# Two-layer transformer with convolution, memory attention and causal attention, transposed activations

A Trainium2 kernel in Tile, and a series of changes to it. Each change is traced through the code, then its result is given.

The kernel keeps the activations `x` transposed in SBUF as eight tiles of 128 features by 256 positions, and streams the packed weights from DRAM in chunks of 2048 columns through three `raw` slots. Most weights are split on ScalarE and VectorE into a high part `wh` and a low part `wl`, and TensorE adds the partial products in PSUM under the tags `mm` (four banks), `aux` (two) and `sc` (two). The feed-forward blocks `a`, `b`, `c` and `d` share the one `hs` slot with `hc`, which carries the convolution and memory data between blocks. Semaphores follow from the recorded reads and writes of each tile. On top of them, `in_order`, `behind` and `tc.issue_after` add pure issue-order edges on single engines.

## The inputs

The reference program's inputs, by name, type and shape:

~~~text
x: float32 [1, 256, 1024]
mem: float32 [1, 256, 1024]
positions: int32 [1, 256]
ffn1_norm_g: float32 [2, 1024]
ffn1_w_gate: float32 [2, 1024, 2816]
ffn1_w_up: float32 [2, 1024, 2816]
ffn1_w_down: float32 [2, 2816, 1024]
mix_norm_g: float32 [2, 1024]
mem_norm_g: float32 [2, 1024]
w_mem_kv: float32 [2, 1024, 512]
mem_q_norm_g: float32 [2, 64]
mem_k_norm_g: float32 [2, 64]
w_o: float32 [2, 1024, 1024]
ffn2_norm_g: float32 [2, 1024]
ffn2_w_gate: float32 [2, 1024, 2816]
ffn2_w_up: float32 [2, 1024, 2816]
ffn2_w_down: float32 [2, 2816, 1024]
a_w_in: float32 [1, 1024, 1792]
a_dw_kernel: float32 [1, 31, 1, 768]
a_dw_bias: float32 [1, 768]
a_ln_g: float32 [1, 768]
a_ln_b: float32 [1, 768]
kv_norm_g: float32 [1024]
w_kv: float32 [1024, 1536]
k_norm_g: float32 [64]
b_w_in: float32 [1, 1024, 1024]
b_q_norm_g: float32 [1, 64]
~~~

## The kernel

This version passes the check below. Parts that the changes do not touch are left out, as marked.

~~~python
from contextlib import ExitStack
import numpy as np
import concourse.bass as bass
import concourse.tile as tile
from concourse import mybir
from concourse._compat import with_exitstack
F32 = mybir.dt.float32
F32R = mybir.dt.float32r
BF16 = mybir.dt.bfloat16
I32 = mybir.dt.int32
AF = mybir.ActivationFunctionType
ALU = mybir.AluOpType
AX = mybir.AxisListType
P = 128
DM = 1024
KD = DM // P
SEQ = 256
NT = SEQ // P
DFF = 2816
KF = DFF // P
HD = 64
MEM_HEADS = 4
MW = MEM_HEADS * HD
PW = DM - MW
BH = PW // HD
NPAIR = BH // 2
CC = PW // P
TAPS = 31
PAD = TAPS - 1
ROT = 16
HALF = ROT // 2
EPS = 1e-6
SCALE = HD ** -0.5
CH = 2048
HC = 1024
NB = 2 * MW
WARM = 12
MASKED = 1e30
SPLIT_CHUNKS = 2
DVE_TAPS = (14, 31, 0, 31, 18)
POOL_TAPS = (17, 0, 31, 0, 13)
HALF_CH = P // 2
SHIFTS = (TAPS + 1) // 2
PADH = PAD // 2
MEM_AT = 9
FIRST_CAT = 3
TURN_AT = 2
SLACK = 64
HOMES = {"ahs": 64, "bhs": 64, "chs": 64, "dhs": 64, "my0": 192, "by0": 192, "ay0": 128, "cat0": 128, "cat1": 128}
Q_AT = 6
CNR_AT = 4
INV_FREQ = [float.fromhex(h) for h in (
    "0x1.0000000000000p+0", "0x1.8d27600000000p-3", "0x1.3411900000000p-5", "0x1.ddee9e0000000p-8",
    "0x1.72ba420000000p-10", "0x1.1f91f00000000p-12", "0x1.be21880000000p-15", "0x1.5a0f4e0000000p-17")]
TWO_PI = 6.283185307179586
# ... lines 56 to 58 left out
ROUND = 12582912.0
V_FFN1, V_MIX, V_MEM, V_FFN2, V_KV = 0, 16, 32, 48, 64
V_TAP = 72
V_CB = V_TAP + CC * TAPS
V_LG = V_CB + CC
V_LB = V_LG + CC
V_PP = V_LB + CC
V_PB = V_PP + 4 * SHIFTS
NV = V_PB + 2
G_MQ, G_MK, G_K, G_Q = 0, 2, 4, 5
NG = 6
C_ID, C_MASK, C_FREQ = 0, P, 2 * P
NCONST = 2 * P + HALF
@with_exitstack
def tile_kernel(ctx: ExitStack, tc: tile.TileContext, w, xT, memT, pos, vec, hg, const, out):
    nc = tc.nc
    yp = ctx.enter_context(tc.tile_pool(name="yp", bufs=2))
    cp = ctx.enter_context(tc.tile_pool(name="cp", bufs=1))
    wp = ctx.enter_context(tc.tile_pool(name="wp", bufs=3))
    tp = ctx.enter_context(tc.tile_pool(name="tp", bufs=2))
    op = ctx.enter_context(tc.tile_pool(name="op", bufs=4))
    hp_ = ctx.enter_context(tc.tile_pool(name="hp", bufs=1))
    ps = ctx.enter_context(tc.tile_pool(name="ps", bufs=2, space=bass.MemoryType.PSUM))
    cst = cp.tile([P, NCONST], F32, name="cst")
    vt = cp.tile([P, NV], F32, name="vt")
    gt = cp.tile([P, NG * HD], F32, name="gt")
    pt = cp.tile([P, NT], I32, name="pt")
    x = cp.tile([P, KD, SEQ], F32, name="x")
    mT = cp.tile([P, KD, SEQ], F32, name="mT", tag="t8k")
    ident = cst[:, C_ID:C_ID + P]
    busy = cp.tile([P, 512], BF16, name="busy")
    nc.vector.memset(busy, 1.0)
    pw = ps.tile([P, 512], F32, name="pw", tag="sc", bufs=2)
    for i in range(WARM):
        nc.tensor.matmul(pw, busy[:, :P], busy, start=True, stop=True)
    onec = cp.tile([P, 1], F32, name="onec")
    nc.vector.memset(onec, 1.0 / DM)
    warm = cp.tile([P, 1], F32, name="warm")
    nc.scalar.dma_start(vt[:, :V_TAP], vec[:, :V_TAP])
    raw0 = wp.tile([P, CH], F32, name="raw0", tag="raw", bufs=3)
    q = HC // 2
    for tiles, cols in ((slice(0, 1), slice(0, q)), (slice(1, 2), slice(q, HC)), (slice(2, 4), slice(HC, CH)),
                        (slice(4, KD), None)):
        nc.sync.dma_start(x[:, tiles], xT[:, tiles])
        if cols is not None:
            nc.sync.dma_start(raw0[:, cols], w[0][:, cols])
    nc.scalar.activation(warm, onec, AF.Silu)
    onel = cp.tile([P, 1], F32, name="onel")
    nc.vector.memset(onel, 1.0 / PW)
    onem = cp.tile([P, P], F32, name="onem")
    nc.vector.memset(onem, 1.0 / PW)
    mhalf = cp.tile([P, 16], F32, name="mhalf")
    nc.vector.memset(mhalf, -0.5)
    state = {"flip": False, "chunk": 0, "half": 0, "raw": None, "order": "", "last": {}}
    def behind(i, other):
        tc.add_manual_dep(i.ins, other.ins.name,
                          mybir.DependencyInfo(mybir.DependencyClass.NoSync, mybir.DependencyReason.DATA),
                          reason="issue order")
    def in_order(engine, i):
        last = state["last"].get(engine)
        if engine in state["order"] and last is not None:
            behind(i, last)
        state["last"][engine] = i
        return i
    def tables(func):
        behind(nc.scalar.activation(warm, onec, func), state["func"])
    def mmul(*a, **k):
        return in_order("P", nc.tensor.matmul(*a, **k))
    def transp(*a, **k):
        in_order("P", nc.tensor.transpose(*a, **k))
    def load_chunk(n):
        if n == 0:
            return raw0
        raw = wp.tile([P, CH], F32, name=f"raw{n}", tag="raw", bufs=3)
        if n < 3:
            nc.sync.dma_start(raw[:, :HC], w[n][:, :HC])
            state["sync"] = nc.sync.dma_start(raw[:, HC:], w[n][:, HC:])
        else:
            state["sync"] = nc.sync.dma_start(raw, w[n])
        return raw
    def raw_chunk():
        assert state["half"] == 0
        state["chunk"] += 1
        return load_chunk(state["chunk"] - 1)
    def half_hi():
        n, h = state["chunk"], state["half"]
        if h == 0:
            state["raw"] = load_chunk(n)
        raw = state["raw"][:, h * HC:(h + 1) * HC]
        wh = op.tile([P, HC], F32R, name=f"wh{n}_{h}", tag="wh", bufs=4)
        wl = op.tile([P, HC], F32R, name=f"wl{n}_{h}", tag="wl", bufs=4)
        state["chunk"], state["half"] = (n, 1) if h == 0 else (n + 1, 0)
        q = HC // 2 if n < 2 else HC
        parts = [slice(c, c + q) for c in range(0, HC, q)]
        def hi(s):
            state["act"] = nc.scalar.activation(wh[:, s], raw[:, s], AF.Copy)
            return state["act"]
        def lo(s):
            state["dve"] = nc.vector.tensor_tensor(wl[:, s], raw[:, s], wh[:, s].bitcast(F32), op=ALU.subtract)
            return state["dve"]
        return wh, wl, parts, hi, lo
    def half_chunk():
        wh, wl, parts, hi, lo = half_hi()
        for s in parts:
            hi(s)
            lo(s)
        return wh, wl
    def tiles_of(n_half):
        for n in range(n_half):
            wh, wl = half_chunk()
            for i in range(8):
                yield wh[:, i * P:(i + 1) * P], wl[:, i * P:(i + 1) * P]
    def mm3(o, wt, y, k, first, last, **kw):
        h, l = wt
        i = mmul(o, h, y[:, k, 0], start=first, stop=False, **kw)
        mmul(o, h, y[:, k, 1], start=False, stop=False, **kw)
        mmul(o, l, y[:, k, 0], start=False, stop=last, **kw)
        return i
    def mm_run(jobs, y, low_first=False):
        passes = []
        for o, wt, k in jobs:
            passes.append((o, wt[0], y[:, k].rearrange("p a s -> p (a s)")))
        for o, wt, k in jobs:
            passes.append((o[:, :SEQ], wt[1], y[:, k, 0]))
        return passes[len(jobs):] + passes[:len(jobs)] if low_first else passes
    def mm_passes(passes, first=True, last=True):
        for i, (o, w_, y_) in enumerate(passes):
            mmul(o, w_, y_, start=first and i == 0, stop=last and i == len(passes) - 1, skip_group_check=True)
    def next_turn():
        state["flip"] = not state["flip"]
        return not state["flip"]
    def mm_group(o, y):
        for k, wt in enumerate(tiles_of(1)):
            mm3(o[:, :SEQ], wt, y, k, k == 0, k == KD - 1)
    def mm_group2(o, y):
        mm_passes(mm_run([(o, wt, k) for k, wt in enumerate(tiles_of(1))], y, next_turn()))
    def both_halves(name, o, tag):
        c = tp.tile([P, SEQ], F32, name=name + "c", tag="cvq")
        nc.scalar.activation(c, o[:, SEQ:], AF.Copy)
        a = tp.tile([P, SEQ], F32, name=name, tag=tag)
        nc.vector.tensor_tensor(a, o[:, :SEQ], c, op=ALU.add)
        return a
    def mm3_tok(o, wh, wl, y, t, k, c, first, last):
        s = slice(t * P, (t + 1) * P)
        mmul(o, y[:, k, 0, s], wh[:, c], start=first, stop=False)
        mmul(o, y[:, k, 0, s], wl[:, c], start=False, stop=False)
        mmul(o, y[:, k, 1, s], wh[:, c], start=False, stop=last)
    def psum(name, tag="mm", bufs=4):
        return ps.tile([P, 512], F32, name=name, tag=tag, bufs=bufs)
    def at_home(t, name):
        a = HOMES.get(name, 0) // 4
        return t[:, a:a + t.shape[1] - SLACK].rearrange("p (k a s) -> p k a s", a=2, s=SEQ)
    def y_tiles(name):
        return at_home(yp.tile([P, KD * 2 * SEQ + SLACK], F32R, name=name, tag="y"), name)
    def y_both(name):
        whole = at_home(yp.tile([P, KD * 2 * SEQ + SLACK], F32, name=name + "w", tag="y"), name)
        return y_tiles(name), whole[:, :, 0]
    def scaled_split(y, src, k, g, on_dve=False):
        if isinstance(y, tuple):
            y, yw = y
            if on_dve:
                nc.vector.tensor_scalar(yw[:, k], src, vt[:, g + k:g + k + 1], None, op0=ALU.mult)
                nc.scalar.activation(y[:, k, 0], src, AF.Copy, scale=vt[:, g + k:g + k + 1])
            else:
                nc.scalar.activation(yw[:, k], src, AF.Copy, scale=vt[:, g + k:g + k + 1])
                nc.scalar.activation(y[:, k, 0], yw[:, k], AF.Copy)
            nc.vector.tensor_tensor(y[:, k, 1], yw[:, k], y[:, k, 0].bitcast(F32), op=ALU.subtract)
            return
        yh, yl = y[:, :, 0], y[:, :, 1]
        if on_dve:
            nc.vector.tensor_scalar(yh[:, k], src, vt[:, g + k:g + k + 1], None, op0=ALU.mult)
        else:
            nc.scalar.activation(yh[:, k], src, AF.Copy, scale=vt[:, g + k:g + k + 1])
        nc.vector.scalar_tensor_tensor(yl[:, k], src, vt[:, g + k:g + k + 1], yh[:, k].bitcast(F32),
                                       op0=ALU.mult, op1=ALU.subtract)
    def square_sum(name, acc, src, first, adder=nc.gpsimd):
        if first:
            nc.scalar.activation(acc, src, AF.Square)
        else:
            sq = tp.tile([P, SEQ], F32, name=name, tag="sq")
            nc.scalar.activation(sq, src, AF.Square)
            adder.tensor_tensor(acc, acc, sq, op=ALU.add)
    def mean_cols(name, acc):
        pr = psum(name + "p", "aux", 2)
        for i in range(NT):
            mmul(pr[:, i:i + 1], acc[:, i * P:(i + 1) * P], onec, start=True, stop=True)
        v = tp.tile([P, NT], F32, name=name + "v", tag="rv")
        nc.vector.tensor_scalar(v, pr[:, :NT], EPS, None, op0=ALU.add)
        state["stat"] = state["last"]["P"]
        return v
    def rstd_cols(name, acc):
        v = mean_cols(name, acc)
        r = tp.tile([P, NT], F32, name=name, tag="rc", bufs=3)
        nc.gpsimd.tensor_tensor(r, v, mhalf[:, :NT], op=ALU.pow)
        return r
    def query_eps(name, v):
        e = cp.tile([P, NT], F32, name=name, tag="qe")
        nc.vector.tensor_scalar(e, v, HD * EPS, None, op0=ALU.mult)
        return e
    def bcast_rows(name, r):
        pb = psum(name + "p", "aux", 2)
        for i in range(NT):
            transp(pb[:, i * P:(i + 1) * P], r[:, i:i + 1].to_broadcast([P, P]), ident)
        state["rows"] = state["last"]["P"]
        rb = tp.tile([P, SEQ], F32, name=name, tag="rb")
        nc.vector.tensor_copy(rb, pb[:, :SEQ])
        return rb
    def norm_stats(name, acc):
        r = rstd_cols(name + "r", acc)
        return r, bcast_rows(name + "b", r)
    def new_acc(name):
        return tp.tile([P, SEQ], F32, name=name, tag="acc")
    def ffn(name, y, acc, nexts, store=False, both=False, hook=None, after=None, hook_down=None, rb=None):
        hs = at_home(hp_.tile([P, KF * 2 * SEQ + SLACK], F32R, name=name + "hs", tag="hs"), name + "hs")
        first = acc is None
        for j in range(KF):
            if hook and j > 1:
                with tc.issue_after(state["act"].ins), tc.issue_after(state["dve"].ins), \
                        tc.issue_after(state["sync"].ins):
                    hook(j)
            if first and j == 0:
                four = [psum(f"{name}{'gu'[i % 2]}{i // 2}") for i in range(4)]
                it = tiles_of(4)
                for k in range(KD):
                    wts = [next(it) for _ in four]
                    for o, wt in zip(four, wts):
                        mm_passes(mm_run([(o, wt, k)], y)[:1], k == 0, False)
                    for o, wt in zip(four, wts):
                        mm_passes(mm_run([(o, wt, k)], y)[1:], False, k == KD - 1)
                acc = new_acc(name + "acc0")
                nc.scalar.dma_start(cst, const)
                sq = cp.tile([P, KD, SEQ], F32, name="sq0", tag="kv")
                for k in range(KD):
                    nc.scalar.activation(sq[:, k], x[:, k], AF.Square)
                n = KD
                while n > 1:
                    n //= 2
# ... lines 296 to 298 left out
                    if n == KD // 2:
                        behind(add, state["dve"])
            if first and j < 2:
                pg, pu = four[2 * j:2 * j + 2]
            else:
                at = ("sc", 2) if first and j == 2 else ()
                pg, pu = psum(f"{name}g{j}", *at), psum(f"{name}u{j}", *at)
                if j == 0:
# ... lines 307 to 312 left out
                else:
                    mm_group2(pg, y)
                    mm_group2(pu, y)
            if rb is None:
                _, rb = norm_stats(name + "n", acc)
            g = both_halves(f"{name}gs{j}", pg, "g")
            nc.vector.tensor_tensor(g, g, rb, op=ALU.mult)
            s = tp.tile([P, SEQ], F32, name=f"{name}s{j}", tag="s")
            state["func"] = nc.scalar.activation(s, g, AF.Silu)
            h = both_halves(f"{name}h{j}", pu, "h")
            nc.vector.tensor_tensor(h, h, s, op=ALU.mult)
            nc.scalar.activation(hs[:, j, 0], h, AF.Copy)
            nc.vector.tensor_tensor(hs[:, j, 1], h, hs[:, j, 0].bitcast(F32), op=ALU.subtract)
        if after:
            tables(after)
        ys = [(y_both if both else y_tiles)(f"{name}y{i}") for i in range(len(nexts))]
        acc = new_acc(name + "acc")
        it = tiles_of(KD * KF // 8)
        for m in range(KD):
            po = psum(f"{name}o{m}")
            if hook_down:
                with tc.issue_after(state["act"].ins):
                    hook_down(m)
            both_sums = m < KD - 1
            if both_sums:
                lead = -m * KF % 8
                cuts = [0] * (lead > 0) + list(range(lead, KF, 8)) + [KF]
                for a, b in zip(cuts, cuts[1:]):
                    jobs = [(po, next(it), k) for k in range(a, b)]
# ... lines 342 to 348 left out
            else:
                d = tp.tile([P, SEQ], F32, name=f"{name}d{m}", tag="g")
# ... lines 351 to 363 left out
    def heads_norm(name, t, n):
        sq = tp.tile([P, MW], F32, name=name + "q", tag="sq")
        nc.scalar.activation(sq[:, :n * HD], t, AF.Square)
        ms = tp.tile([P, 4], F32, name=name + "m", tag="ms")
        nc.vector.tensor_reduce(ms[:, :n], sq[:, :n * HD].rearrange("p (h d) -> p h d", d=HD), axis=AX.X, op=ALU.add)
        return ms
    def rope(name, q3, t):
        n = q3.shape[1]
        a = tp.tile([P, 4, ROT], F32, name=name + "a", tag="ra")
        b = tp.tile([P, 4, ROT], F32, name=name + "b", tag="rbb")
        nc.vector.tensor_tensor(a[:, :n], q3[:, :, :ROT], cosT[:, t, None, :].to_broadcast([P, n, ROT]), op=ALU.mult)
        nc.vector.tensor_tensor(b[:, :n, :HALF], q3[:, :, HALF:ROT],
                                sinT[:, t, None, :HALF].to_broadcast([P, n, HALF]), op=ALU.mult)
        nc.vector.tensor_tensor(b[:, :n, HALF:], q3[:, :, :HALF],
                                sinT[:, t, None, HALF:].to_broadcast([P, n, HALF]), op=ALU.mult)
        nc.vector.tensor_tensor(q3[:, :, :ROT], a[:, :n], b[:, :n], op=ALU.add)
    def gain_b(g, n):
        return gt[:, None, g * HD:(g + 1) * HD].to_broadcast([P, n, HD])
    def to_heads_T(name, src, dst, pair0, t, tag="aux"):
        pp = psum(name, tag, 2)
        for i in range(2):
            transp(pp[:, i * P:(i + 1) * P], src[:, i * P:(i + 1) * P], ident)
        nc.scalar.activation(dst[:, pair0:pair0 + 2, t * P:(t + 1) * P],
                             pp[:, :2 * P].rearrange("p (a b) -> p a b", a=2), AF.Copy)
    def proj(name, y, *uses):
        os_ = [psum(f"{name}{t}") for t in range(NT)]
        n = MW * len(uses)
        if isinstance(y, tuple):
            raw = raw_chunk()
            for k in range(KD):
                for t in range(NT):
                    mmul(os_[t][:, :n], y[1][:, k, t * P:(t + 1) * P], raw[:, k * n:(k + 1) * n],
                         start=k == 0, stop=k == KD - 1)
        else:
            per = HC // n
            for k0 in range(0, KD, per):
                wh, wl = half_chunk()
                for t in range(NT):
                    for i in range(per):
                        k = k0 + i
                        mm3_tok(os_[t][:, :n], wh, wl, y, t, k, slice(i * n, (i + 1) * n), k == 0, k == KD - 1)
        for t in range(NT):
            for i, use in enumerate(uses):
                use(t, os_[t][:, i * MW:(i + 1) * MW])
    def keys(name, r, g, dst, pair0, rot, defer=None):
        def use(t, o):
            tt = tp.tile([P, MW], F32, name=f"{name}t{t}", tag="tok")
            nc.scalar.activation(tt, o, AF.Copy, scale=r[:, t:t + 1])
            ms = heads_norm(f"{name}s{t}", tt, 4)
            v = tp.tile([P, 4], F32, name=f"{name}v{t}", tag="hv")
            nc.vector.tensor_scalar(v, ms, 1.0 / HD, EPS, op0=ALU.mult, op1=ALU.add)
            rk = tp.tile([P, 4], F32, name=f"{name}r{t}", tag="hr")
            nc.gpsimd.tensor_tensor(rk, v, mhalf[:, :4], op=ALU.pow)
            t3 = tt.rearrange("p (h d) -> p h d", d=HD)
            nc.vector.tensor_tensor(t3, t3, rk[:, :, None].to_broadcast([P, 4, HD]), op=ALU.mult)
            nc.gpsimd.tensor_tensor(t3, t3, gain_b(g, 4), op=ALU.mult)
            if rot:
                rope(f"{name}o{t}", t3, t)
            def turn():
                to_heads_T(f"{name}p{t}", tt, dst, pair0, t)
            if defer is None:
                turn()
            else:
                defer.append(turn)
        return use
    def values(name, r, dst, col0):
        def use(t, o):
            nc.scalar.activation(dst[:, t, col0:col0 + MW], o, AF.Copy, scale=r[:, t:t + 1])
        return use
    def queries(name, e, g, dst, pair0, rot, scaler, defer=None):
        def use(t, o):
            ms = heads_norm(f"{name}s{t}", o, 4)
            qg = tp.tile([P, MW], F32, name=f"{name}t{t}", tag="tok")
            q3 = qg.rearrange("p (h d) -> p h d", d=HD)
            nc.vector.tensor_tensor(q3, o.rearrange("p (h d) -> p h d", d=HD), gain_b(g, 4), op=ALU.mult)
            v = tp.tile([P, 4], F32, name=f"{name}v{t}", tag="hv")
            nc.vector.tensor_scalar(v, ms, e[:, t:t + 1], None, op0=ALU.add)
            c = tp.tile([P, 4], F32, name=f"{name}c{t}", tag="hr")
# ... lines 442 to 445 left out
            def turn():
                to_heads_T(f"{name}p{t}", qg, dst, pair0, t, "aux" if defer is None else "sc")
# ... lines 448 to 452 left out
    def attend_pair(name, qT, kT, v, vcol0, pair, causal, tag, done, o_tag=("mm", 4)):
        hs = [slice(e * HD, (e + 1) * HD) for e in range(2)]
        S = [psum(f"{name}s{e}", *(("mm", 4) if tag == "mm" else ("sc", 2))) for e in range(2)]
# ... lines 456 to 470 left out
        nb = [tp.tile([P, NT], F32, name=f"{name}n{e}", tag="nb", bufs=4) for e in range(2)]
# ... lines 472 to 479 left out
        pr = [tp.tile([P, 512], F32, name=f"{name}p{e}", tag="pr", bufs=4) for e in range(2)]
        sm = [tp.tile([P, NT], F32, name=f"{name}u{e}", tag="sm", bufs=4) for e in range(2)]
# ... lines 482 to 487 left out
        for e in range(2):
            rs = tp.tile([P, NT], F32, name=f"{name}rs{e}", tag="rs", bufs=4)
# ... lines 490 to 503 left out
        pT = [tp.tile([P, 512], F32, name=f"{name}t{e}", tag="pT") for e in range(2)]
# ... lines 505 to 522 left out
    def to_cat(cat, kc):
        def done(o):
            state["func"] = in_order("A", nc.scalar.activation(cat[:, kc, 0], o, AF.Copy))
            in_order("V", nc.vector.tensor_tensor(cat[:, kc, 1], o, cat[:, kc, 0].bitcast(F32), op=ALU.subtract))
        return done
    def to_whole(dst, i):
        def done(o):
            in_order("A", nc.scalar.activation(dst[:, i], o, AF.Copy))
        return done
    def go(head, n):
        for _ in range(n):
            next(head)
    def mem_prep(layer):
        y = y_tiles(f"my{layer}")
        for k in range(KD):
            scaled_split(y, mT[:, k], k, V_MEM + layer * KD)
        return y
    def mem_kv(layer, y, rm):
        kT = cp.tile([P, 2, SEQ], F32, name=f"mk{layer}", tag="mk")
        v = cp.tile([P, NT, MW], F32, name=f"mv{layer}", tag="mv")
        proj(f"mkv{layer}", y, keys(f"mk{layer}", rm, G_MK + layer, kT, 0, False), values(f"mv{layer}", rm, v, 0))
        return kT, v
# ... lines 545 to 559 left out
    def out_sums(name):
        o = []
        for m in range(0, KD, 2):
            po = psum(f"{name}o{m}")
            o += [po[:, :SEQ], po[:, SEQ:]]
            yield o
    def out_first(i, m):
        if m % 2:
            behind(i, state["first"])
        else:
            state["first"] = i
    def out_end(m, o, ys, acc, g, name):
        nc.vector.tensor_tensor(x[:, m], o[m], x[:, m], op=ALU.add)
        scaled_split(ys, x[:, m], m, g)
        square_sum(f"{name}q{m}", acc, x[:, m], m == 0)
# ... lines 575 to 595 left out
    def prepare(j):
# ... lines 597 to 607 left out
        nc.sync.dma_start(gt, hg)
        nc.sync.dma_start(mT, memT)
        nc.vector.tensor_copy(identb, ident)
        nc.vector.tensor_tensor(ident2, ident[:, :HALF_CH], ident[:, HALF_CH:], op=ALU.add)
        nc.vector.tensor_copy(maskb, cst[:, C_MASK:C_MASK + P])
        for g, n in ((G_MQ, 2), (G_Q, 1)):
            gn = gt[:, g * HD:(g + n) * HD]
            nc.vector.tensor_scalar(gn, gn, -1.0, None, op0=ALU.mult)
        posf = cp.tile([P, NT], F32, name="posf")
        nc.vector.tensor_copy(posf, pt)
        ang = cp.tile([P, NT, HALF], F32, name="ang")
        for i in range(NT):
            nc.vector.tensor_scalar(ang[:, i], cst[:, C_FREQ:C_FREQ + HALF], posf[:, i:i + 1], None, op0=ALU.mult)
        for shift, dst in ((0.25, cosT), (0.0, sinT)):
            kk = tp.tile([P, NT, HALF], F32, name="kk", tag="kk")
            nc.vector.tensor_scalar(kk, ang, 1.0 / TWO_PI, shift, op0=ALU.mult, op1=ALU.add)
            nc.vector.tensor_scalar(kk, kk, ROUND, ROUND, op0=ALU.add, op1=ALU.subtract)
            rr = tp.tile([P, NT, HALF], F32, name="rr", tag="rr")
# ... lines 626 to 636 left out
    macc = tp.tile([P, SEQ], F32, name="macc", tag="macc", bufs=1)
    def square_tiles():
        sq = cp.tile([P, KD, SEQ], F32, name="sqm", tag="kv")
        for k in range(KD):
            nc.scalar.activation(sq[:, k], mT[:, k], AF.Square)
        n = KD
        while n > 1:
            n //= 2
            nc.vector.tensor_tensor(macc if n == 1 else sq[:, :n].rearrange("p k s -> p (k s)"),
                                    sq[:, :n].rearrange("p k s -> p (k s)"),
                                    sq[:, n:2 * n].rearrange("p k s -> p (k s)"), op=ALU.add)
    identb = cp.tile([P, P], BF16, name="identb")
    maskb = cp.tile([P, P], BF16, name="maskb")
    cosT = cp.tile([P, NT, ROT], F32, name="cosT")
    sinT = cp.tile([P, NT, ROT], F32, name="sinT")
    rm = cp.tile([P, NT], F32, name="rm")
    diag = cp.tile([P, 2, SHIFTS, P], F32, name="diag", tag="kv")
    ident2 = cp.tile([P, HALF_CH], F32, name="ident2")
    def diagonals(m):
        for i in range(m * 4 * SHIFTS // KD, (m + 1) * 4 * SHIFTS // KD):
            g, s, p = i // (2 * SHIFTS), i // 2 % SHIFTS, i % 2
            nc.scalar.activation(diag[:, g, s, p * HALF_CH:(p + 1) * HALF_CH], ident2, AF.Copy,
                                 scale=vt[:, V_PP + i:V_PP + i + 1])
    (y,), acc = ffn("a", y, None, (V_MIX,), both=True, hook=prepare, after=AF.Sigmoid, hook_down=diagonals)
    hc = hp_.tile([P, KF * 2 * SEQ + SLACK], F32, name="hc", tag="hs")
    hp = hc[:, :CC * (PAD + SEQ)].rearrange("p (c s) -> p c s", c=CC)
    whole = hc[:, CC * (PAD + SEQ):CC * (PAD + SEQ) + 2 * SEQ].rearrange("p (i s) -> p i s", i=2)
    cv = hc[:, KF * SEQ:KF * SEQ + CC * SEQ].rearrange("p (c s) -> p c s", c=CC)
    my1 = hc[:, (KF + CC) * SEQ:(KF + CC + KD) * SEQ].rearrange("p (k s) -> p k s", k=KD)
    nc.gpsimd.memset(hp[:, :, :PAD], 0.0)
    acc_p = [psum("cvp0", "aux", 2), psum("cvp1", "sc", 2)]
    hq = hp[:, CC - 1].rearrange("p (g s) -> p g s", g=2)
    nc.gpsimd.memset(hq[:, 1, :PADH], 0.0)
    tap = [[vt[:, V_TAP + c * TAPS + i:V_TAP + c * TAPS + i + 1] for i in range(TAPS)] for c in range(CC)]
    bias = [vt[:, V_CB + c:V_CB + c + 1] for c in range(CC)]
    rr = {}
    def whole_group(o, raw, i, ks):
        for k in ks:
            mmul(o[:, :SEQ], raw[:, (i * KD + k) * P:(i * KD + k + 1) * P], y[1][:, k], start=k == 0, stop=k == KD - 1)
    def glu_in(c):
        pa, pg = psum(f"ca{c}"), psum(f"cg{c}")
        if c == 0:
            state["order"] = "P"
            wts = [list(tiles_of(1)) for _ in range(2)]
            for k in range(KD - 1):
# ... lines 682 to 689 left out
            r = tp.tile([P, NT], F32, name="cnr", tag="rc", bufs=3)
# ... lines 691 to 701 left out
        else:
            raw = raw_chunk()
            whole_group(pa, raw, 0, range(KD))
            whole_group(pg, raw, 1, range(KD))
        glu_out(c, pa, pg)
    def glu_out(c, pa, pg):
        with tc.high_priority():
            g = tp.tile([P, SEQ], F32, name=f"cgs{c}", tag="g")
            nc.vector.tensor_tensor(g, pg[:, :SEQ], rr["b"], op=ALU.mult)
            s = tp.tile([P, SEQ], F32, name=f"cs{c}", tag="s")
            state["func"] = nc.scalar.activation(s, g, AF.Sigmoid)
            a = tp.tile([P, SEQ], F32, name=f"cas{c}", tag="h")
# ... lines 714 to 723 left out
    def win(c, i):
        return hp[:, c, i:i + SEQ]
    def conv(c):
        nd, np_ = DVE_TAPS[c], POOL_TAPS[c]
        bi = bias[c]
        if np_:
            nc.scalar.activation(cv[:, c], win(c, nd), AF.Identity, scale=tap[c][nd], bias=bias[c])
            for i in range(nd + 1, nd + np_):
                q = tp.tile([P, SEQ], F32, name=f"cq{c}_{i}", tag="cvq")
# ... lines 733 to 735 left out
        if nd:
            o = acc_p[c == 1][:, (c == 3) * SEQ:((c == 3) + 1) * SEQ]
            nc.vector.tensor_scalar(o, win(c, 0), tap[c][0], bi, op0=ALU.mult,
                                    op1=ALU.bypass if bi is None else ALU.add)
            for i in range(1, nd):
                end = i == nd - 1 and bi is not None
                nc.vector.scalar_tensor_tensor(cv[:, c] if end else o, win(c, i), tap[c][i], o,
                                               op0=ALU.mult, op1=ALU.add)
            if bi is None:
                state["last"]["V"] = nc.vector.tensor_tensor(cv[:, c], o, cv[:, c], op=ALU.add)
    qT = cp.tile([P, 2, SEQ], F32, name="q0T", tag="q0T")
    kT, v = kv0
    for c in range(CC):
# ... lines 749 to 753 left out
        if 0 < c < CC - 1:
            for k in range(2 * c - 2, 2 * c):
                behind(nc.scalar.activation(my1[:, k], mT[:, k], AF.Copy,
                                            scale=vt[:, V_MEM + KD + k:V_MEM + KD + k + 1]), state["func"])
    tables(AF.Exp)
    turns = []
    proj("mq0", y, queries("mq0", rr["e"], G_MQ, qT, 0, False, nc.vector, turns))
    pairs = [attend_pair(f"am0{i}", qT, kT, v, i * P, i, False, "mm" if i else "sc", to_whole(whole, i), ("sc", 2))
             for i in range(2)]
    last = psum("cvp2")
    for g in range(2):
        for s in range(SHIFTS):
            mmul(last[:, g * P:(g + 1) * P], diag[:, g, s], hq[:, g, s:s + P], start=s == 0, stop=s == SHIFTS - 1)
    for g in range(2):
        for p in range(2):
            r = slice(p * HALF_CH, (p + 1) * HALF_CH)
            dst = cv[g * HALF_CH:(g + 1) * HALF_CH, CC - 1].rearrange("p (t q) -> p q t", q=2)[:, p]
            nc.scalar.activation(dst, last[r, g * P:(g + 1) * P], AF.Identity, bias=vt[r, V_PB + g:V_PB + g + 1])
    state["order"] = "PVA"
    kvs = cp.tile([P, (2 * NPAIR + 4) * SEQ], F32, name="kvs", tag="kv")
    kTs = kvs[:, :NPAIR * SEQ].rearrange("p (a s) -> p a s", a=NPAIR)
# ... lines 775 to 777 left out
    mem_turns = []
    mem1 = mem_kv_steps("mkv1", my1, keys("mk1", rm, G_MK + 1, kv1[0], 0, False, mem_turns), values("mv1", rm, kv1[1], 0))
    def A(i):
        return in_order("A", i)
    def V(i):
        return in_order("V", i)
    go(mem1, 6)
    for turn in turns:
        turn()
    go(mem1, 2)
    go(pairs[0], 1)
    go(pairs[1], 1)
    go(mem1, 2)
    pm = psum("lnm", "aux", 2)
    by_end = (5, 0, 1, 2, 3, 4)
    for c in by_end:
        mmul(pm[:, :SEQ], onem, cv[:, c], start=c == by_end[0], stop=c == by_end[-1])
    for pair in pairs:
        go(pair, 2)
    go(pairs[0], 1)
    mean = tp.tile([P, SEQ], F32, name="mean", tag="macc", bufs=1)
    V(nc.vector.tensor_copy(mean, pm[:, :SEQ]))
    go(mem1, 4)
    go(pairs[0], 1)
    go(mem1, 2)
    pv = psum("lnv", "sc", 2)
    for c in range(CC):
# ... lines 805 to 810 left out
    A(nc.scalar.activation(warm, onec, AF.Silu))
    go(pairs[1], 1)
    go(pairs[0], 2)
    vc = tp.tile([P, NT], F32, name="lnvc", tag="rv")
    V(nc.vector.tensor_scalar(vc, pv[:, :SEQ].rearrange("p (i s) -> p i s", i=NT)[:, :, 0], EPS, None, op0=ALU.add))
    rl = tp.tile([P, NT], F32, name="lnr", tag="rc", bufs=3)
    nc.gpsimd.tensor_tensor(rl, vc, mhalf[:, :NT], op=ALU.pow)
    go(pairs[1], 1)
    go(pairs[0], 1)
    raw_m = raw_chunk()
    *_, o = out_sums("oa")
    def mem_rows(k, ms=range(KD)):
        for m in ms:
            c = (k * KD + m) * P
            i = mmul(o[m], raw_m[:, c:c + P], whole[:, k], start=k == 0 and m % 2 == 0, stop=False,
                     skip_group_check=True)
            if k == 0:
                out_first(i, m)
    mem_rows(0, range(KD - 2))
    halves = [half_hi() for _ in range(FIRST_CAT)]
    def high(i):
        A(halves[i][3](halves[i][2][0]))
    def low(i):
        V(halves[i][4](halves[i][2][0]))
    high(0)
    go(pairs[1], 1)
    rlb = psum("lnbp", "sc", 2)
    for i in range(NT):
        transp(rlb[:, i * P:(i + 1) * P], rl[:, i:i + 1].to_broadcast([P, P]), ident)
    high(1)
    low(0)
    go(pairs[1], 2)
    mem_rows(0, range(KD - 2, KD))
    mem_rows(1)
    low(1)
    cat = y_tiles("cat0")
    ln = {}
    def z_of(c):
        ln[c] = tp.tile([P, SEQ], F32, name=f"lz{c}", tag="g")
        V(nc.vector.tensor_tensor(ln[c], cv[:, c], rlb[:, :SEQ], op=ALU.mult))
    def silu_of(c):
        p_ = tp.tile([P, SEQ], F32, name=f"lp{c}", tag="s")
        A(nc.scalar.activation(p_, ln[c], AF.Silu, scale=vt[:, V_LG + c:V_LG + c + 1],
                               bias=vt[:, V_LB + c:V_LB + c + 1]))
        A(nc.scalar.activation(cat[:, c, 0], p_, AF.Copy))
        ln[c] = p_
# ... lines 857 to 866 left out
    for k, (wh, wl, *_) in enumerate(halves):
        for m in range(KD):
            s = slice(m * P, (m + 1) * P)
            mm3(o[m], (wh[:, s], wl[:, s]), cat, k, False, False, skip_group_check=True)
        if k < NT:
            mem_turns[k]()
    state["order"] = ""
    ys = y_tiles("oay")
    acc = new_acc("oaacc")
    it = tiles_of(CC - FIRST_CAT)
    for m in range(KD):
        for k in range(FIRST_CAT, CC):
            mm3(o[m], next(it), cat, k, False, k == CC - 1, skip_group_check=True)
        out_end(m, o, ys, acc, V_FFN2, "oa")
    y = ys
    (ykv, y), acc = ffn("b", y, acc, (V_KV, V_FFN1 + KD))
    rkv, rows = norm_stats("rkv", acc)
    kuse = [keys(f"sk{i}", rkv, G_K, kTs, 2 * i, True) for i in range(3)]
    vuse = [values(f"sv{i}", rkv, vs, i * MW) for i in range(3)]
    proj("kv0", ykv, kuse[0], kuse[1])
    proj("kv1", ykv, kuse[2], vuse[0])
    proj("kv2", ykv, vuse[1], vuse[2])
    (y,), acc = ffn("c", y, acc, (V_MIX + KD,), after=AF.Exp, rb=rows)
    re = query_eps("rqe", mean_cols("rq", acc))
    qT = cp.tile([P, KD, SEQ], F32, name="q1T", tag="t8k")
    cat = y_tiles("cat1")
    kT, v = kv1
    mq = qT[:, NPAIR:]
    pairs = [attend_pair(f"am1{i}", mq, kT, v, i * P, i, False, "mm" if i % 2 else "sc", to_cat(cat, CC + i))
# ... lines 896 to 900 left out
    proj("bq1", y, queries("bq1", re, G_Q, qT, 2, True, nc.gpsimd))
    go(pairs[0], 3)
    turns = []
    proj("bq2", y, queries("bq2", re, G_Q, qT, 4, True, nc.gpsimd, turns))
    oproj = out_proj("ob", cat, V_FFN2 + KD)
    state["order"] = "PVA"
    go(pairs[1], 2)
    n = len(pairs)
    for p in range(n + 1):
        if p < n:
            go(pairs[p], 1)
        if p == TURN_AT:
            for turn in turns:
                turn()
        if p + 2 < n:
            go(pairs[p + 2], 2)
        if p + 1 < n:
            go(pairs[p + 1], 1)
        if p:
            go(pairs[p - 1], 2)
        if p < n:
            go(pairs[p], 2)
        if p >= n - 2:
            next(oproj)
    tables(AF.Silu)
    state["order"] = ""
    next(oproj)
    y, acc = next(oproj)
    ffn("d", y, acc, (), store=True)
    assert state["chunk"] * CH * P == w.shape[0] * CH * P, state
def _pack_weights(np_, d):
    parts = []
    def a_tiles(m, ks, ncol):
        return m.reshape(ks, P, ncol, P).transpose(1, 2, 0, 3)
    def chunks(t):
        t = t.reshape(P, -1, CH)
        parts.append(t.transpose(1, 0, 2))
    def pair(m0, m1, n):
        a, b = a_tiles(m0, KD, n), a_tiles(m1, KD, n)
        chunks(np_.stack([a, b], axis=2))
    def blocks(m, n):
        return m.reshape(KD, P, m.shape[1] // n, n).transpose(1, 2, 0, 3)
    def cols(m, n=NB):
        chunks(blocks(m, n))
    def out_w(m, early=0):
        t = a_tiles(m, KD, KD)
        chunks(t[:, :, CC:].transpose(0, 2, 1, 3))
        rest = [t[:, :, :early].transpose(0, 2, 1, 3).reshape(P, -1), t[:, :, early:CC].reshape(P, -1)]
        chunks(np_.concatenate(rest, axis=1))
    def ffn_kv(which, layer, memory):
        pair(d[f"{which}_w_gate"][layer], d[f"{which}_w_up"][layer], KF)
        if memory:
            up = parts.pop()
            cols(d["w_mem_kv"][layer])
            kv = parts.pop()
            parts.append(np_.concatenate([up[:MEM_AT], kv, up[MEM_AT:]], axis=0))
        chunks(a_tiles(d[f"{which}_w_down"][layer], KF, KD))
# ... lines 958 to 965 left out
    parts.append(np_.concatenate([up[:Q_AT], q, up[Q_AT:]], axis=0))
    cols(d["w_mem_kv"][1])
    out_w(d["w_o"][0], FIRST_CAT)
    ffn_kv("ffn2", 0, False)
    cols(d["w_kv"])
    ffn_kv("ffn1", 1, False)
    b_in = d["b_w_in"][0]
    cols(np_.concatenate([b_in[:, PW:], b_in[:, :PW]], axis=1), MW)
    out_w(d["w_o"][1])
    ffn_kv("ffn2", 1, False)
    return np_.ascontiguousarray(np_.concatenate(parts, axis=0))
def _pack_vectors(np_, d):
    def c(v):
        return v.reshape(-1, P).T
# ... lines 980 to 985 left out
    parts += [c(d["a_dw_bias"][0]), c(d["a_ln_g"][0]), c(d["a_ln_b"][0])]
    last = np_.zeros((HALF_CH, 2, 2 * SHIFTS + 2), np_.float32)
    last[:, :, 1:1 + TAPS] = taps[:, -P:].reshape(TAPS, 2, HALF_CH).transpose(2, 1, 0)
    i = np_.arange(SHIFTS)[None, :, None] * 2 + np_.arange(2)[:, None, None] - np_.arange(2)[None, None, :] + 1
    t = last[:, :, i]
    parts.append(t.transpose(2, 0, 1, 3, 4).reshape(P, 4 * SHIFTS))
    parts.append(np_.tile(d["a_dw_bias"][0][-P:].reshape(2, HALF_CH).T, (2, 1)))
    return np_.ascontiguousarray(np_.concatenate(parts, axis=1))
def _constants(np_):
    c = np_.zeros((P, NCONST), np_.float32)
    c[:, C_ID:C_ID + P] = np_.eye(P, dtype=np_.float32)
    q, k = np_.arange(P)[:, None], np_.arange(P)[None, :]
    c[:, C_MASK:C_MASK + P] = np_.where(k <= q, 0.0, MASKED)
    c[:, C_FREQ:] = np_.asarray(INV_FREQ, np_.float32)[None, :]
    return c
def kernel(**inputs):
    import concourse.bacc as bacc
    from concourse.bass_utils import run_bass_kernel_spmd
    d = {k: np.asarray(v) for k, v in inputs.items()}
    def tr(a):
        return np.ascontiguousarray(a[0].T.reshape(KD, P, SEQ).transpose(1, 0, 2))
    hg = np.concatenate([d["mem_q_norm_g"][0], d["mem_q_norm_g"][1], d["mem_k_norm_g"][0], d["mem_k_norm_g"][1],
                         d["k_norm_g"], d["b_q_norm_g"][0]])
    arrays = {
        "w": _pack_weights(np, d),
        "xT": tr(d["x"]),
        "memT": tr(d["mem"]),
        "pos": np.ascontiguousarray(d["positions"].reshape(NT, P).T),
        "vec": _pack_vectors(np, d),
        "hg": np.ascontiguousarray(np.broadcast_to(hg[None, :], (P, NG * HD))),
        "const": _constants(np),
    }
    nc = bacc.Bacc("TRN2", target_bir_lowering=False, num_devices=1, dynamic_dma_scratch_size=8192)
    args = [nc.dram_tensor(f"in_{n}", a.shape, mybir.dt.from_np(a.dtype), kind="ExternalInput").ap()
            for n, a in arrays.items()]
    out = nc.dram_tensor("out", (KD, P, SEQ), F32, kind="ExternalOutput").ap()
    with tile.TileContext(nc, schedule_with_timeline_sim=True) as tc:
        tile_kernel(tc, *args, out)
    r = run_bass_kernel_spmd(nc, [{f"in_{n}": a for n, a in arrays.items()}], core_ids=[0])
# ... lines 1025 to 1027 left out
~~~

## The check

Each version is built for the chip and then run in the instruction-level simulator with its race detector on. The run must end, and the outputs must be finite and agree with the reference within bounds. A version can fail by a data race (a PSUM bank conflict among them), a semaphore race, a deadlock, NaN or inf, wrong values, a read of memory that it has not written, or a refusal by the build. The simulator fills memory that was never written with NaN and refuses most reads of bytes that still belong to an earlier tile. Tile gives a tile its slot at its first write; tiles of one tag take their slots in the order in which the code first writes them, while other ready work may be reordered; a deadlock over slots is found when the kernel is built.

## Change 1, to the kernel above

~~~diff
--- before.py
+++ after.py
@@ -286,7 +286,7 @@
                     for o, wt in zip(four, wts):
                         mm_passes(mm_run([(o, wt, k)], y)[1:], False, k == KD - 1)
                 acc = new_acc(name + "acc0")
-                nc.scalar.dma_start(cst, const)
+                nc.sync.dma_start(cst, const)
                 sq = cp.tile([P, KD, SEQ], F32, name="sq0", tag="kv")
                 for k in range(KD):
                     nc.scalar.activation(sq[:, k], x[:, k], AF.Square)
@@ -658,7 +658,7 @@
             nc.scalar.activation(diag[:, g, s, p * HALF_CH:(p + 1) * HALF_CH], ident2, AF.Copy,
                                  scale=vt[:, V_PP + i:V_PP + i + 1])
     (y,), acc = ffn("a", y, None, (V_MIX,), both=True, hook=prepare, after=AF.Sigmoid, hook_down=diagonals)
-    hc = hp_.tile([P, KF * 2 * SEQ + SLACK], F32, name="hc", tag="hs")
+    hc = hp_.tile([P, KF * 2 * SEQ], F32, name="hc", tag="hs")
     hp = hc[:, :CC * (PAD + SEQ)].rearrange("p (c s) -> p c s", c=CC)
     whole = hc[:, CC * (PAD + SEQ):CC * (PAD + SEQ) + 2 * SEQ].rearrange("p (i s) -> p i s", i=2)
     cv = hc[:, KF * SEQ:KF * SEQ + CC * SEQ].rearrange("p (c s) -> p c s", c=CC)
~~~

The change issues the load of `cst` from `nc.sync` instead of `nc.scalar`, and allocates `hc` without the extra `SLACK` columns. Two things are to be checked: whether the `cst` load can issue among the weight loads on the sync queue and lands before every read of `cst`, and whether `hp`, `whole`, `cv` and `my1` all end within the first `KF * 2 * SEQ` columns of `hc`.

`nc.sync.dma_start(cst, const)` stands under `if first and j == 0`, after `it = tiles_of(4)` has given all its 32 tiles. Those four halves are chunks 0 and 1: `raw0`, loaded at the start, and `raw1`, which takes the second of three `raw` slots. The sync loads traced ahead of it therefore wait for no slot, and `cst` has a slot of its own in `cp`. The printed reads of `cst` are traced later; the first are the transposes with `ident` in `bcast_rows`, reached through `norm_stats(name + "n", acc)`, and the reads in `prepare`, called only at `j > 1`. Each is ordered behind a generated wait on the load's completion semaphore, which by the Trainium skill's page "DMA: Bandwidth & Descriptors" means at its full count that the data has landed. The issuing queue does not matter to that wait.

`KF * 2 * SEQ` is 11264. `hp` spans columns 0 to 1716, `whole` ends at 2228, `cv` runs from 5632 to 7168 and `my1` from 7168 to 9216. Every view ends inside the tile, with 2048 columns to spare.

Verdict: it passes the check.

Result: the version passed the check.

## Change 2, to the kernel above

~~~diff
--- before.py
+++ after.py
@@ -94,12 +94,14 @@
     onec = cp.tile([P, 1], F32, name="onec")
     nc.vector.memset(onec, 1.0 / DM)
     warm = cp.tile([P, 1], F32, name="warm")
+    nc.scalar.dma_start(x[:, :1], xT[:, :1])
     nc.scalar.dma_start(vt[:, :V_TAP], vec[:, :V_TAP])
     raw0 = wp.tile([P, CH], F32, name="raw0", tag="raw", bufs=3)
     q = HC // 2
-    for tiles, cols in ((slice(0, 1), slice(0, q)), (slice(1, 2), slice(q, HC)), (slice(2, 4), slice(HC, CH)),
-                        (slice(4, KD), None)):
-        nc.sync.dma_start(x[:, tiles], xT[:, tiles])
+    for tiles, cols in ((None, slice(0, q)), (slice(1, 2), slice(q, HC)), (slice(2, 4), slice(HC, HC + q)),
+                        (None, slice(HC + q, CH)), (slice(4, 6), None)):
+        if tiles is not None:
+            nc.sync.dma_start(x[:, tiles], xT[:, tiles])
         if cols is not None:
             nc.sync.dma_start(raw0[:, cols], w[0][:, cols])
     nc.scalar.activation(warm, onec, AF.Silu)
~~~

The change moves the first `x` tile's load to `nc.scalar` and recuts the sync queue's opening loads of `x` and `raw0` into smaller pieces. Two things are to be checked: whether the four column ranges written to `raw0` together cover all `CH` columns, and whether the loads of `x` together write all `KD` tiles before `ffn` reads them.

`q` is 512, so the four ranges written to `raw0` are 0 to 512, 512 to 1024, 1024 to 1536 and 1536 to 2048. They join without a gap and end at `CH`. The weight chunk is complete.

For `x`, `nc.scalar` loads tile 0. The tuples on `nc.sync` load `slice(1, 2)`, `slice(2, 4)` and `slice(4, 6)`, and the two that begin with `None` load none of `x`. That is tiles 0 to 5. `KD` is 8, and the range that used to be `slice(4, KD)` has become `slice(4, 6)`, so tiles 6 and 7, 2048 bytes on each partition, have no load.

`ffn("a", y, None, ...)` takes the branch with `first` true and runs `nc.scalar.activation(sq[:, k], x[:, k], AF.Square)` for every `k` in `range(KD)`. At `k` equal to 6 it reads bytes of `x` that nothing has written. No wait can guard that read, because no earlier write exists to wait for. The later writer in `out_end` adds to `x[:, m]` and so reads it as well. A chip would compute with whatever those bytes held.

Verdict: it reads memory that it has not written, or goes out of bounds.

Result: the version read memory that it had not written, or went out of bounds.

~~~text
RuntimeError: Attempt to read data for sbuf tensor x_80 (id: 10) accessed memory that's uninitialized
~~~

## Change 3, on top of change 1

~~~diff
--- before.py
+++ after.py
@@ -45,8 +45,6 @@
 MEM_AT = 9
 FIRST_CAT = 3
 TURN_AT = 2
-SLACK = 64
-HOMES = {"ahs": 64, "bhs": 64, "chs": 64, "dhs": 64, "my0": 192, "by0": 192, "ay0": 128, "cat0": 128, "cat1": 128}
 Q_AT = 6
 CNR_AT = 4
 INV_FREQ = [float.fromhex(h) for h in (
@@ -94,12 +92,14 @@
     onec = cp.tile([P, 1], F32, name="onec")
     nc.vector.memset(onec, 1.0 / DM)
     warm = cp.tile([P, 1], F32, name="warm")
+    nc.scalar.dma_start(x[:, :1], xT[:, :1])
     nc.scalar.dma_start(vt[:, :V_TAP], vec[:, :V_TAP])
     raw0 = wp.tile([P, CH], F32, name="raw0", tag="raw", bufs=3)
     q = HC // 2
-    for tiles, cols in ((slice(0, 1), slice(0, q)), (slice(1, 2), slice(q, HC)), (slice(2, 4), slice(HC, CH)),
-                        (slice(4, KD), None)):
-        nc.sync.dma_start(x[:, tiles], xT[:, tiles])
+    for tiles, cols in ((None, slice(0, q)), (slice(1, 2), slice(q, HC)), (slice(2, 4), slice(HC, HC + q)),
+                        (None, slice(HC + q, CH)), (slice(4, 6), None)):
+        if tiles is not None:
+            nc.sync.dma_start(x[:, tiles], xT[:, tiles])
         if cols is not None:
             nc.sync.dma_start(raw0[:, cols], w[0][:, cols])
     nc.scalar.activation(warm, onec, AF.Silu)
@@ -205,13 +205,10 @@
         mmul(o, y[:, k, 1, s], wh[:, c], start=False, stop=last)
     def psum(name, tag="mm", bufs=4):
         return ps.tile([P, 512], F32, name=name, tag=tag, bufs=bufs)
-    def at_home(t, name):
-        a = HOMES.get(name, 0) // 4
-        return t[:, a:a + t.shape[1] - SLACK].rearrange("p (k a s) -> p k a s", a=2, s=SEQ)
     def y_tiles(name):
-        return at_home(yp.tile([P, KD * 2 * SEQ + SLACK], F32R, name=name, tag="y"), name)
+        return yp.tile([P, KD, 2, SEQ], F32R, name=name, tag="y")
     def y_both(name):
-        whole = at_home(yp.tile([P, KD * 2 * SEQ + SLACK], F32, name=name + "w", tag="y"), name)
+        whole = yp.tile([P, KD, 2, SEQ], F32, name=name + "w", tag="y")
         return y_tiles(name), whole[:, :, 0]
     def scaled_split(y, src, k, g, on_dve=False):
         if isinstance(y, tuple):
@@ -268,9 +265,9 @@
         return r, bcast_rows(name + "b", r)
     def new_acc(name):
         return tp.tile([P, SEQ], F32, name=name, tag="acc")
-    def ffn(name, y, acc, nexts, store=False, both=False, hook=None, after=None, hook_down=None, rb=None):
-        hs = at_home(hp_.tile([P, KF * 2 * SEQ + SLACK], F32R, name=name + "hs", tag="hs"), name + "hs")
-        first = acc is None
+    def ffn(name, y, acc, nexts, store=False, both=False, hook=None, after=None, hook_down=None):
+        hs = hp_.tile([P, KF, 2, SEQ], F32R, name=name + "hs", tag="hs")
+        rb, first = None, acc is None
         for j in range(KF):
             if hook and j > 1:
                 with tc.issue_after(state["act"].ins), tc.issue_after(state["dve"].ins), \
@@ -781,10 +778,9 @@
         return in_order("A", i)
     def V(i):
         return in_order("V", i)
-    go(mem1, 6)
+    go(mem1, 8)
     for turn in turns:
         turn()
-    go(mem1, 2)
     go(pairs[0], 1)
     go(pairs[1], 1)
     go(mem1, 2)
@@ -819,14 +815,14 @@
     go(pairs[0], 1)
     raw_m = raw_chunk()
     *_, o = out_sums("oa")
-    def mem_rows(k, ms=range(KD)):
-        for m in ms:
+    def mem_rows(k):
+        for m in range(KD):
             c = (k * KD + m) * P
             i = mmul(o[m], raw_m[:, c:c + P], whole[:, k], start=k == 0 and m % 2 == 0, stop=False,
                      skip_group_check=True)
             if k == 0:
                 out_first(i, m)
-    mem_rows(0, range(KD - 2))
+    mem_rows(0)
     halves = [half_hi() for _ in range(FIRST_CAT)]
     def high(i):
         A(halves[i][3](halves[i][2][0]))
@@ -840,7 +836,6 @@
     high(1)
     low(0)
     go(pairs[1], 2)
-    mem_rows(0, range(KD - 2, KD))
     mem_rows(1)
     low(1)
     cat = y_tiles("cat0")
@@ -880,13 +875,13 @@
         out_end(m, o, ys, acc, V_FFN2, "oa")
     y = ys
     (ykv, y), acc = ffn("b", y, acc, (V_KV, V_FFN1 + KD))
-    rkv, rows = norm_stats("rkv", acc)
+    rkv = rstd_cols("rkv", acc)
     kuse = [keys(f"sk{i}", rkv, G_K, kTs, 2 * i, True) for i in range(3)]
     vuse = [values(f"sv{i}", rkv, vs, i * MW) for i in range(3)]
     proj("kv0", ykv, kuse[0], kuse[1])
     proj("kv1", ykv, kuse[2], vuse[0])
     proj("kv2", ykv, vuse[1], vuse[2])
-    (y,), acc = ffn("c", y, acc, (V_MIX + KD,), after=AF.Exp, rb=rows)
+    (y,), acc = ffn("c", y, acc, (V_MIX + KD,), after=AF.Exp)
     re = query_eps("rqe", mean_cols("rq", acc))
     qT = cp.tile([P, KD, SEQ], F32, name="q1T", tag="t8k")
     cat = y_tiles("cat1")
@@ -1015,7 +1010,7 @@
         "hg": np.ascontiguousarray(np.broadcast_to(hg[None, :], (P, NG * HD))),
         "const": _constants(np),
     }
-    nc = bacc.Bacc("TRN2", target_bir_lowering=False, num_devices=1, dynamic_dma_scratch_size=8192)
+    nc = bacc.Bacc("TRN2", target_bir_lowering=False, num_devices=1)
     args = [nc.dram_tensor(f"in_{n}", a.shape, mybir.dt.from_np(a.dtype), kind="ExternalInput").ap()
             for n, a in arrays.items()]
     out = nc.dram_tensor("out", (KD, P, SEQ), F32, kind="ExternalOutput").ap()
~~~

The change recuts the opening loads, drops `SLACK`, `HOMES` and the `rb` argument, regroups the `mem1` and `mem_rows` steps, and uses the default DMA scratch size. Two things are to be checked: whether the opening loads write all `KD` tiles of `x` before they are read, and whether `o[6]` and `o[7]` can get their `mm` slot while `pairs[1]` is unfinished.

The opening loads of `x` are `x[:, :1]` on `nc.scalar`, then `slice(1, 2)`, `slice(2, 4)` and `slice(4, 6)` on `nc.sync`. The tuples that begin with `None` skip the load of `x`. Six of the `KD` = 8 tiles are written, and the version it starts from covered the last four with `slice(4, KD)`. In `ffn("a", y, None, ...)`, `first` is still true, since the new line sets `rb, first = None, acc is None`. The loop `nc.scalar.activation(sq[:, k], x[:, k], AF.Square)` then reads tiles 6 and 7 of `x`, which no instruction has written. The four pieces of `raw0` do cover 2048 columns, so the weights are not at fault. On a chip the stale bytes would enter the sums.

`out_sums("oa")` draws four `mm` tiles, and the fourth carries `o[6]` and `o[7]`. `mem_rows(0)` opens it after five steps of `pairs[1]`. Those matmuls follow the whole of `ffn("a")`, and `out_end` adds their sums to an `x` that already lacked two tiles. The unwritten read is independent of that slot.

Verdict: it reads memory that it has not written, or goes out of bounds.

Result: the version read memory that it had not written, or went out of bounds.

~~~text
RuntimeError: Attempt to read data for sbuf tensor x_80 (id: 10) accessed memory that's uninitialized
~~~

## Change 4, on top of change 1

This one passes the check and is taken as given; later changes start from it.

~~~diff
--- before.py
+++ after.py
@@ -45,8 +45,6 @@
 MEM_AT = 9
 FIRST_CAT = 3
 TURN_AT = 2
-SLACK = 64
-HOMES = {"ahs": 64, "bhs": 64, "chs": 64, "dhs": 64, "my0": 192, "by0": 192, "ay0": 128, "cat0": 128, "cat1": 128}
 Q_AT = 6
 CNR_AT = 4
 INV_FREQ = [float.fromhex(h) for h in (
@@ -94,14 +92,16 @@
     onec = cp.tile([P, 1], F32, name="onec")
     nc.vector.memset(onec, 1.0 / DM)
     warm = cp.tile([P, 1], F32, name="warm")
+    nc.scalar.dma_start(x[:, :1], xT[:, :1])
     nc.scalar.dma_start(vt[:, :V_TAP], vec[:, :V_TAP])
-    raw0 = wp.tile([P, CH], F32, name="raw0", tag="raw", bufs=3)
+    raws = [wp.tile([P, CH], F32, name=f"raw{n}", tag="raw", bufs=3) for n in range(2)]
     q = HC // 2
-    for tiles, cols in ((slice(0, 1), slice(0, q)), (slice(1, 2), slice(q, HC)), (slice(2, 4), slice(HC, CH)),
-                        (slice(4, KD), None)):
-        nc.sync.dma_start(x[:, tiles], xT[:, tiles])
-        if cols is not None:
-            nc.sync.dma_start(raw0[:, cols], w[0][:, cols])
+    for n, cols, tiles in ((0, slice(0, q), 1), (0, slice(q, HC), 2), (0, slice(HC, HC + q), 0),
+                           (0, slice(HC + q, CH), 4), (1, slice(0, HC), 6), (1, slice(HC, CH), 0)):
+        loaded = nc.sync.dma_start(raws[n][:, cols], w[n][:, cols])
+        if tiles:
+            s = slice(tiles, 2 * (tiles // 2 + 1))
+            nc.sync.dma_start(x[:, s], xT[:, s])
     nc.scalar.activation(warm, onec, AF.Silu)
     onel = cp.tile([P, 1], F32, name="onel")
     nc.vector.memset(onel, 1.0 / PW)
@@ -109,7 +109,7 @@
     nc.vector.memset(onem, 1.0 / PW)
     mhalf = cp.tile([P, 16], F32, name="mhalf")
     nc.vector.memset(mhalf, -0.5)
-    state = {"flip": False, "chunk": 0, "half": 0, "raw": None, "order": "", "last": {}}
+    state = {"flip": False, "chunk": 0, "half": 0, "raw": None, "order": "", "last": {}, "sync": loaded}
     def behind(i, other):
         tc.add_manual_dep(i.ins, other.ins.name,
                           mybir.DependencyInfo(mybir.DependencyClass.NoSync, mybir.DependencyReason.DATA),
@@ -127,8 +127,8 @@
     def transp(*a, **k):
         in_order("P", nc.tensor.transpose(*a, **k))
     def load_chunk(n):
-        if n == 0:
-            return raw0
+        if n < 2:
+            return raws[n]
         raw = wp.tile([P, CH], F32, name=f"raw{n}", tag="raw", bufs=3)
         if n < 3:
             nc.sync.dma_start(raw[:, :HC], w[n][:, :HC])
@@ -205,13 +205,10 @@
         mmul(o, y[:, k, 1, s], wh[:, c], start=False, stop=last)
     def psum(name, tag="mm", bufs=4):
         return ps.tile([P, 512], F32, name=name, tag=tag, bufs=bufs)
-    def at_home(t, name):
-        a = HOMES.get(name, 0) // 4
-        return t[:, a:a + t.shape[1] - SLACK].rearrange("p (k a s) -> p k a s", a=2, s=SEQ)
     def y_tiles(name):
-        return at_home(yp.tile([P, KD * 2 * SEQ + SLACK], F32R, name=name, tag="y"), name)
+        return yp.tile([P, KD, 2, SEQ], F32R, name=name, tag="y")
     def y_both(name):
-        whole = at_home(yp.tile([P, KD * 2 * SEQ + SLACK], F32, name=name + "w", tag="y"), name)
+        whole = yp.tile([P, KD, 2, SEQ], F32, name=name + "w", tag="y")
         return y_tiles(name), whole[:, :, 0]
     def scaled_split(y, src, k, g, on_dve=False):
         if isinstance(y, tuple):
@@ -268,9 +265,9 @@
         return r, bcast_rows(name + "b", r)
     def new_acc(name):
         return tp.tile([P, SEQ], F32, name=name, tag="acc")
-    def ffn(name, y, acc, nexts, store=False, both=False, hook=None, after=None, hook_down=None, rb=None):
-        hs = at_home(hp_.tile([P, KF * 2 * SEQ + SLACK], F32R, name=name + "hs", tag="hs"), name + "hs")
-        first = acc is None
+    def ffn(name, y, acc, nexts, store=False, both=False, hook=None, after=None, hook_down=None):
+        hs = hp_.tile([P, KF, 2, SEQ], F32R, name=name + "hs", tag="hs")
+        rb, first = None, acc is None
         for j in range(KF):
             if hook and j > 1:
                 with tc.issue_after(state["act"].ins), tc.issue_after(state["dve"].ins), \
@@ -781,10 +778,9 @@
         return in_order("A", i)
     def V(i):
         return in_order("V", i)
-    go(mem1, 6)
+    go(mem1, 8)
     for turn in turns:
         turn()
-    go(mem1, 2)
     go(pairs[0], 1)
     go(pairs[1], 1)
     go(mem1, 2)
@@ -819,14 +815,14 @@
     go(pairs[0], 1)
     raw_m = raw_chunk()
     *_, o = out_sums("oa")
-    def mem_rows(k, ms=range(KD)):
-        for m in ms:
+    def mem_rows(k):
+        for m in range(KD):
             c = (k * KD + m) * P
             i = mmul(o[m], raw_m[:, c:c + P], whole[:, k], start=k == 0 and m % 2 == 0, stop=False,
                      skip_group_check=True)
             if k == 0:
                 out_first(i, m)
-    mem_rows(0, range(KD - 2))
+    mem_rows(0)
     halves = [half_hi() for _ in range(FIRST_CAT)]
     def high(i):
         A(halves[i][3](halves[i][2][0]))
@@ -840,7 +836,6 @@
     high(1)
     low(0)
     go(pairs[1], 2)
-    mem_rows(0, range(KD - 2, KD))
     mem_rows(1)
     low(1)
     cat = y_tiles("cat0")
@@ -880,13 +875,13 @@
         out_end(m, o, ys, acc, V_FFN2, "oa")
     y = ys
     (ykv, y), acc = ffn("b", y, acc, (V_KV, V_FFN1 + KD))
-    rkv, rows = norm_stats("rkv", acc)
+    rkv = rstd_cols("rkv", acc)
     kuse = [keys(f"sk{i}", rkv, G_K, kTs, 2 * i, True) for i in range(3)]
     vuse = [values(f"sv{i}", rkv, vs, i * MW) for i in range(3)]
     proj("kv0", ykv, kuse[0], kuse[1])
     proj("kv1", ykv, kuse[2], vuse[0])
     proj("kv2", ykv, vuse[1], vuse[2])
-    (y,), acc = ffn("c", y, acc, (V_MIX + KD,), after=AF.Exp, rb=rows)
+    (y,), acc = ffn("c", y, acc, (V_MIX + KD,), after=AF.Exp)
     re = query_eps("rqe", mean_cols("rq", acc))
     qT = cp.tile([P, KD, SEQ], F32, name="q1T", tag="t8k")
     cat = y_tiles("cat1")
@@ -1015,7 +1010,7 @@
         "hg": np.ascontiguousarray(np.broadcast_to(hg[None, :], (P, NG * HD))),
         "const": _constants(np),
     }
-    nc = bacc.Bacc("TRN2", target_bir_lowering=False, num_devices=1, dynamic_dma_scratch_size=8192)
+    nc = bacc.Bacc("TRN2", target_bir_lowering=False, num_devices=1)
     args = [nc.dram_tensor(f"in_{n}", a.shape, mybir.dt.from_np(a.dtype), kind="ExternalInput").ap()
             for n, a in arrays.items()]
     out = nc.dram_tensor("out", (KD, P, SEQ), F32, kind="ExternalOutput").ap()
~~~

## Change 5, on top of change 4

~~~diff
--- before.py
+++ after.py
@@ -92,16 +92,14 @@
     onec = cp.tile([P, 1], F32, name="onec")
     nc.vector.memset(onec, 1.0 / DM)
     warm = cp.tile([P, 1], F32, name="warm")
-    nc.scalar.dma_start(x[:, :1], xT[:, :1])
     nc.scalar.dma_start(vt[:, :V_TAP], vec[:, :V_TAP])
-    raws = [wp.tile([P, CH], F32, name=f"raw{n}", tag="raw", bufs=3) for n in range(2)]
+    raw0 = wp.tile([P, CH], F32, name="raw0", tag="raw", bufs=3)
     q = HC // 2
-    for n, cols, tiles in ((0, slice(0, q), 1), (0, slice(q, HC), 2), (0, slice(HC, HC + q), 0),
-                           (0, slice(HC + q, CH), 4), (1, slice(0, HC), 6), (1, slice(HC, CH), 0)):
-        loaded = nc.sync.dma_start(raws[n][:, cols], w[n][:, cols])
-        if tiles:
-            s = slice(tiles, 2 * (tiles // 2 + 1))
-            nc.sync.dma_start(x[:, s], xT[:, s])
+    for tiles, cols in ((slice(0, 1), slice(0, q)), (slice(1, 2), slice(q, HC)), (slice(2, 4), slice(HC, CH)),
+                        (slice(4, KD), None)):
+        nc.sync.dma_start(x[:, tiles], xT[:, tiles])
+        if cols is not None:
+            nc.sync.dma_start(raw0[:, cols], w[0][:, cols])
     nc.scalar.activation(warm, onec, AF.Silu)
     onel = cp.tile([P, 1], F32, name="onel")
     nc.vector.memset(onel, 1.0 / PW)
@@ -109,7 +107,7 @@
     nc.vector.memset(onem, 1.0 / PW)
     mhalf = cp.tile([P, 16], F32, name="mhalf")
     nc.vector.memset(mhalf, -0.5)
-    state = {"flip": False, "chunk": 0, "half": 0, "raw": None, "order": "", "last": {}, "sync": loaded}
+    state = {"flip": False, "chunk": 0, "half": 0, "raw": None, "order": "", "last": {}}
     def behind(i, other):
         tc.add_manual_dep(i.ins, other.ins.name,
                           mybir.DependencyInfo(mybir.DependencyClass.NoSync, mybir.DependencyReason.DATA),
@@ -127,8 +125,8 @@
     def transp(*a, **k):
         in_order("P", nc.tensor.transpose(*a, **k))
     def load_chunk(n):
-        if n < 2:
-            return raws[n]
+        if n == 0:
+            return raw0
         raw = wp.tile([P, CH], F32, name=f"raw{n}", tag="raw", bufs=3)
         if n < 3:
             nc.sync.dma_start(raw[:, :HC], w[n][:, :HC])
@@ -283,7 +281,7 @@
                     for o, wt in zip(four, wts):
                         mm_passes(mm_run([(o, wt, k)], y)[1:], False, k == KD - 1)
                 acc = new_acc(name + "acc0")
-                nc.sync.dma_start(cst, const)
+                nc.scalar.dma_start(cst, const)
                 sq = cp.tile([P, KD, SEQ], F32, name="sq0", tag="kv")
                 for k in range(KD):
                     nc.scalar.activation(sq[:, k], x[:, k], AF.Square)
~~~

The change returns to preloading only `raw0`, with `x` loaded in four pieces on `nc.sync`, and issues the `cst` load from `nc.scalar`. Two things are to be checked: whether `state["sync"]` is set by `load_chunk` before the first `tc.issue_after` that reads it, and whether the loads of `x` and `raw0` cover every tile and column that `ffn` reads.

`state` now begins without a `"sync"` key. The printed use of it, `tc.issue_after(state["sync"].ins)`, stands under `if hook and j > 1`, so it is first reached at `j` equal to 2; `hook_down` uses only `state["act"]`. At `j` equal to 0 the first block draws `it = tiles_of(4)` four times for each of eight `k`, which is all four halves. The third half starts chunk 1: `half_hi` calls `load_chunk(1)`, and its branch `n < 3` assigns `state["sync"]` to the load of `raw[:, HC:]`. The key exists two iterations before it is read.

The four loads of `x` bring 1, 1, 2 and 4 tiles, together all eight. `raw0` receives columns 0 to 512, 512 to 1024 and 1024 to 2048, and the fourth tuple has `None` for its columns. Chunk 1 is written whole by the two loads in `load_chunk`, in the second of three `raw` slots. The `cst` load only changes its issuing engine. It stays traced ahead of `norm_stats` and of `prepare`, whose reads are ordered behind it by generated waits.

Verdict: it passes the check.

Result: the version passed the check.
